# Start of the first projection: the second w_x slab loaded, split and consumed in two halves, and the first y tiles accumulated k by k

A Trainium2 kernel in raw Bass, reviewed for correctness before it was run.

## The reference

~~~python
import jax, jax.numpy as jnp
from jax import lax
import numpy as np
D_MODEL = 1024
BATCH = 1
SEQ = 512
DEPTH = 2
DEC_BATCH = 8
DEC_SEQ = 4
PAST_LEN = 2048
PAGE_SIZE = 128
N_MIXERS = 2
N_LRU_LAYERS = (DEPTH + 1) // 2
N_SWA_LAYERS = DEPTH // 2
D_RNN = D_MODEL
LRU_BLOCKS = 8
LRU_BLOCK = D_RNN // LRU_BLOCKS
CONV_W = 4
LRU_C = 8.0
N_HEADS = 16
HEAD_DIM = 64
N_KV_HEADS = 2
GROUP = N_HEADS // N_KV_HEADS
WINDOW = 128
BLK = WINDOW
QKV_DIM = (N_HEADS + 2 * N_KV_HEADS) * HEAD_DIM
D_FF = 4 * D_MODEL
ALPHA = (2.0 * DEPTH) ** 0.25
BETA = (8.0 * DEPTH) ** -0.25
LN_EPS = 1e-5
kernel_name = 'hybrid_rglru_swa_sink_decoder_step'
def layer_norm(x, g, b):
    xf = x.astype(jnp.float32)
    mu = jnp.mean(xf, axis=-1, keepdims=True)
    var = jnp.mean(jnp.square(xf - mu), axis=-1, keepdims=True)
    return ((xf - mu) * lax.rsqrt(var + LN_EPS) * g.astype(jnp.float32) + b.astype(jnp.float32)).astype(x.dtype)
def squared_relu_mlp(x, w_up, w_down):
    return jnp.square(jax.nn.relu(x @ w_up)) @ w_down
def recurrent_mixer(x, h0, conv_buf, w_x, b_x, w_y, b_y, conv_w, conv_b,
                    w_ga, b_ga, w_gi, b_gi, lam, w_out, b_out):
    B, T, _ = x.shape
    y = jax.nn.gelu(x @ w_y + b_y, approximate=True)
    u = x @ w_x + b_x
    upad = jnp.concatenate([conv_buf.astype(u.dtype), u], axis=1)
    xc = conv_b + sum(conv_w[k] * upad[:, k:k + T] for k in range(CONV_W))
    new_buf = upad[:, T:]
    xb = xc.reshape(B, T, LRU_BLOCKS, LRU_BLOCK)
    r = jax.nn.sigmoid(jnp.einsum('btni,nij->btnj', xb, w_ga) + b_ga).reshape(B, T, D_RNN)
    gi = jax.nn.sigmoid(jnp.einsum('btni,nij->btnj', xb, w_gi) + b_gi).reshape(B, T, D_RNN)
    log_a = -LRU_C * r.astype(jnp.float32) * jax.nn.softplus(-lam.astype(jnp.float32))
    a = jnp.exp(log_a)
    mult = jnp.sqrt(-jnp.expm1(2.0 * log_a))
    bterm = mult * (gi * xc).astype(jnp.float32)
    bterm = bterm.at[:, 0].add(a[:, 0] * h0.astype(jnp.float32))
    def combine(left, right):
        a1, b1 = left
        a2, b2 = right
        return a1 * a2, a2 * b1 + b2
    _, h = lax.associative_scan(combine, (a, bterm), axis=1)
    out = (h.astype(x.dtype) * y) @ w_out + b_out
    return out, h[:, -1].astype(x.dtype), new_buf
def split_qkv(x, w_qkv, b_qkv):
    B, T, _ = x.shape
    qkv = x @ w_qkv + b_qkv
    nq = N_HEADS * HEAD_DIM
    nk = N_KV_HEADS * HEAD_DIM
    q = qkv[..., :nq].reshape(B, T, N_KV_HEADS, GROUP, HEAD_DIM) * (HEAD_DIM ** -0.5)
    k = qkv[..., nq:nq + nk].reshape(B, T, N_KV_HEADS, HEAD_DIM)
    v = qkv[..., nq + nk:].reshape(B, T, N_KV_HEADS, HEAD_DIM)
    return q, k, v
def softmax_with_sink(scores, mask, sink):
    s = jnp.where(mask, scores, -jnp.inf)
    m = jnp.maximum(jnp.max(s, axis=-1, keepdims=True), sink)
    p = jnp.exp(s - m)
    return p / (jnp.sum(p, axis=-1, keepdims=True) + jnp.exp(sink - m))
def swa_prompt(x, w_qkv, b_qkv, sinks, w_o, b_o):
    B, S, _ = x.shape
    NB = S // BLK
    q, k, v = split_qkv(x, w_qkv, b_qkv)
    qb = q.reshape(B, NB, BLK, N_KV_HEADS, GROUP, HEAD_DIM)
    kb = k.reshape(B, NB, BLK, N_KV_HEADS, HEAD_DIM)
    vb = v.reshape(B, NB, BLK, N_KV_HEADS, HEAD_DIM)
    def band(t):
        prev = jnp.concatenate([jnp.zeros_like(t[:, :1]), t[:, :-1]], axis=1)
        return jnp.concatenate([prev, t], axis=2)
    kband, vband = band(kb), band(vb)
    scores = jnp.einsum('bnqkgd,bnskd->bnkgqs', qb, kband).astype(jnp.float32)
    blk0 = jnp.arange(NB)[:, None] * BLK
    qpos = blk0 + jnp.arange(BLK)[None, :]
    kpos = blk0 - BLK + jnp.arange(2 * BLK)[None, :]
    diff = qpos[:, :, None] - kpos[:, None, :]
    mask = (diff >= 0) & (diff < WINDOW) & (kpos[:, None, :] >= 0)
    sink = sinks.astype(jnp.float32).reshape(N_KV_HEADS, GROUP)[None, None, :, :, None, None]
    probs = softmax_with_sink(scores, mask[None, :, None, None], sink)
    o = jnp.einsum('bnkgqs,bnskd->bnqkgd', probs.astype(v.dtype), vband)
    out = o.reshape(B, S, N_HEADS * HEAD_DIM) @ w_o + b_o
    keep = min(WINDOW, S)
    return out, k[:, S - keep:], v[:, S - keep:]
def swa_sample(x, cache_k, cache_v, w_qkv, b_qkv, sinks, w_o, b_o):
    B, T, _ = x.shape
    w_buf = cache_k.shape[1]
    q, k, v = split_qkv(x, w_qkv, b_qkv)
    k_all = jnp.concatenate([cache_k.astype(k.dtype), k], axis=1)
    v_all = jnp.concatenate([cache_v.astype(v.dtype), v], axis=1)
    scores = jnp.einsum('bqkgd,bskd->bkgqs', q, k_all).astype(jnp.float32)
    qpos = PAST_LEN + jnp.arange(T)
    kpos = jnp.concatenate([PAST_LEN - w_buf + jnp.arange(w_buf), PAST_LEN + jnp.arange(T)])
    diff = qpos[:, None] - kpos[None, :]
    mask = (diff >= 0) & (diff < WINDOW)
    sink = sinks.astype(jnp.float32).reshape(N_KV_HEADS, GROUP)[None, :, :, None, None]
    probs = softmax_with_sink(scores, mask, sink)
    o = jnp.einsum('bkgqs,bskd->bqkgd', probs.astype(v.dtype), v_all)
    out = o.reshape(B, T, N_HEADS * HEAD_DIM) @ w_o + b_o
    return out, k_all[:, T:], v_all[:, T:]
def setup_inputs(seed: int = 0) -> dict:
    key = jax.random.key(seed)
    ks = iter(jax.random.split(key, 40))
    nrm = lambda shape, scale: jax.random.normal(next(ks), shape, jnp.float32) * scale
    w_buf = min(WINDOW, PAST_LEN)
    a0 = jax.random.uniform(next(ks), (N_LRU_LAYERS, D_RNN), jnp.float32, minval=0.9, maxval=0.999)
    return {
        'x_prompt': nrm((BATCH, SEQ, D_MODEL), 1.0),
        'x_sample': nrm((DEC_BATCH, DEC_SEQ, D_MODEL), 1.0),
        'state_lru_h': nrm((N_LRU_LAYERS, DEC_BATCH, D_RNN), 0.5),
        'state_lru_conv': nrm((N_LRU_LAYERS, DEC_BATCH, CONV_W - 1, D_RNN), 1.0),
        'cache_swa_k': nrm((N_SWA_LAYERS, DEC_BATCH, w_buf, N_KV_HEADS, HEAD_DIM), 1.0),
        'cache_swa_v': nrm((N_SWA_LAYERS, DEC_BATCH, w_buf, N_KV_HEADS, HEAD_DIM), 1.0),
        'lru_w_x': nrm((N_LRU_LAYERS, D_MODEL, D_RNN), D_MODEL ** -0.5),
        'lru_b_x': nrm((N_LRU_LAYERS, D_RNN), 0.01),
        'lru_w_y': nrm((N_LRU_LAYERS, D_MODEL, D_RNN), D_MODEL ** -0.5),
        'lru_b_y': nrm((N_LRU_LAYERS, D_RNN), 0.01),
        'lru_conv_w': nrm((N_LRU_LAYERS, CONV_W, D_RNN), CONV_W ** -0.5),
        'lru_conv_b': nrm((N_LRU_LAYERS, D_RNN), 0.01),
        'lru_w_ga': nrm((N_LRU_LAYERS, LRU_BLOCKS, LRU_BLOCK, LRU_BLOCK), LRU_BLOCK ** -0.5),
        'lru_b_ga': nrm((N_LRU_LAYERS, LRU_BLOCKS, LRU_BLOCK), 0.01),
        'lru_w_gi': nrm((N_LRU_LAYERS, LRU_BLOCKS, LRU_BLOCK, LRU_BLOCK), LRU_BLOCK ** -0.5),
        'lru_b_gi': nrm((N_LRU_LAYERS, LRU_BLOCKS, LRU_BLOCK), 0.01),
        'lru_lam': jnp.log(a0) - jnp.log1p(-a0),
        'lru_w_out': nrm((N_LRU_LAYERS, D_RNN, D_MODEL), BETA * D_RNN ** -0.5),
        'lru_b_out': nrm((N_LRU_LAYERS, D_MODEL), 0.01),
        'swa_w_qkv': nrm((N_SWA_LAYERS, D_MODEL, QKV_DIM), D_MODEL ** -0.5),
        'swa_b_qkv': nrm((N_SWA_LAYERS, QKV_DIM), 0.02),
        'swa_sinks': nrm((N_SWA_LAYERS, N_HEADS), 1.0),
        'swa_w_o': nrm((N_SWA_LAYERS, N_HEADS * HEAD_DIM, D_MODEL), BETA * (N_HEADS * HEAD_DIM) ** -0.5),
        'swa_b_o': nrm((N_SWA_LAYERS, D_MODEL), 0.01),
        'mlp_w_up': nrm((DEPTH, D_MODEL, D_FF), D_MODEL ** -0.5),
        'mlp_w_down': nrm((DEPTH, D_FF, D_MODEL), BETA * D_FF ** -0.5),
        'ln1_g': 1.0 + nrm((DEPTH, D_MODEL), 0.01),
        'ln1_b': nrm((DEPTH, D_MODEL), 0.01),
        'ln2_g': 1.0 + nrm((DEPTH, D_MODEL), 0.01),
        'ln2_b': nrm((DEPTH, D_MODEL), 0.01),
    }
def reference(x_prompt, x_sample, state_lru_h, state_lru_conv, cache_swa_k, cache_swa_v,
              lru_w_x, lru_b_x, lru_w_y, lru_b_y, lru_conv_w, lru_conv_b,
              lru_w_ga, lru_b_ga, lru_w_gi, lru_b_gi, lru_lam, lru_w_out, lru_b_out,
              swa_w_qkv, swa_b_qkv, swa_sinks, swa_w_o, swa_b_o,
              mlp_w_up, mlp_w_down, ln1_g, ln1_b, ln2_g, ln2_b):
    xp, xs = x_prompt, x_sample
    h_p, conv_p, k_p, v_p = [], [], [], []
    h_s, conv_s, k_s, v_s = [], [], [], []
    for i in range(DEPTH):
        j = i // N_MIXERS
        if i % N_MIXERS == 0:
            params = (lru_w_x[j], lru_b_x[j], lru_w_y[j], lru_b_y[j], lru_conv_w[j], lru_conv_b[j],
                      lru_w_ga[j], lru_b_ga[j], lru_w_gi[j], lru_b_gi[j], lru_lam[j],
                      lru_w_out[j], lru_b_out[j])
            h0 = jnp.zeros((xp.shape[0], D_RNN), xp.dtype)
            buf0 = jnp.zeros((xp.shape[0], CONV_W - 1, D_RNN), xp.dtype)
            mp, hp, cp = recurrent_mixer(xp, h0, buf0, *params)
            ms, hs, cs = recurrent_mixer(xs, state_lru_h[j], state_lru_conv[j], *params)
            h_p.append(hp); conv_p.append(cp); h_s.append(hs); conv_s.append(cs)
        else:
            params = (swa_w_qkv[j], swa_b_qkv[j], swa_sinks[j], swa_w_o[j], swa_b_o[j])
            mp, kp, vp = swa_prompt(xp, *params)
            ms, ks_, vs_ = swa_sample(xs, cache_swa_k[j], cache_swa_v[j], *params)
            k_p.append(kp); v_p.append(vp); k_s.append(ks_); v_s.append(vs_)
        xp = layer_norm(ALPHA * xp + mp, ln1_g[i], ln1_b[i])
        xs = layer_norm(ALPHA * xs + ms, ln1_g[i], ln1_b[i])
        xp = layer_norm(ALPHA * xp + squared_relu_mlp(xp, mlp_w_up[i], mlp_w_down[i]), ln2_g[i], ln2_b[i])
        xs = layer_norm(ALPHA * xs + squared_relu_mlp(xs, mlp_w_up[i], mlp_w_down[i]), ln2_g[i], ln2_b[i])
    return (xp, xs,
            jnp.stack(h_p), jnp.stack(conv_p), jnp.stack(k_p), jnp.stack(v_p),
            jnp.stack(h_s), jnp.stack(conv_s), jnp.stack(k_s), jnp.stack(v_s))
_drawn_inputs = setup_inputs
def setup_inputs(seed=0):
    import zlib
    import numpy as np
    out = dict(_drawn_inputs(seed))
    spreads = {}
    factors = {'lru_b_y': 21.574,
     'lru_b_ga': 24.629,
     'lru_b_gi': 8.0,
     'lru_b_out': 7.281,
     'swa_sinks': 47.957,
     'swa_b_o': 29.162,
     'ln1_g': 3.982,
     'ln1_b': 10.005,
     'ln2_g': 3.832,
     'ln2_b': 11.801,
     'swa_b_qkv': 8.0}
    for name, (base, spread) in spreads.items():
        noise = np.random.default_rng([zlib.crc32(name.encode()), seed]).standard_normal(out[name].shape)
        drawn = base * np.exp(spread * noise) if base else spread * noise
        out[name] = __import__('jax').numpy.asarray(drawn.astype(out[name].dtype))
    for name, factor in factors.items():
        out[name] = (out[name] * factor).astype(out[name].dtype)
    return out
~~~

## The kernel before

This version passed the check below.

Parts that the change does not touch are left out, as marked.

~~~python
import numpy as np
import concourse.bass as bass
from concourse import mybir
from contextlib import ExitStack
F32 = mybir.dt.float32
F32R = mybir.dt.float32r
ALU = mybir.AluOpType
ACT = mybir.ActivationFunctionType
AX = mybir.AxisListType
D = 1024
SEQ, DEC_B, DEC_T = 512, 8, 4
NS = DEC_B * DEC_T
TOK = SEQ + NS
KT = D // 128
DFF = 4 * D
CHUNKS = DFF // 512
WIN = 128
NB = SEQ // WIN
NKV, GRP, HD = 2, 8, 64
CONV = 4
ALPHA = float(4.0 ** 0.25)
EPS = 1e-5
NEG = -1.0e30
HALF = [(0, 256), (256, TOK - 256)]
HW = TOK - 256
BW = TOK // 2
BLOCK = [(0, BW), (BW, BW)]
VEC = {}
# ... lines 29 to 35 left out
NVEC = _at
# ... lines 37 to 40 left out
TILES = (0, 1, 2, 4, 5, 6, 3, 7, 8, 12, 9, 16, 13, 10, 14, 11, 15)
DEC = TILES.index(16)
PROBS = 4
SPAN = 260
STAGES = 4
WARM = 13
SLOTS = 8
BANKS = 8
H11, H22, S1, S2, H12, S4, S3, H21 = range(8)
ROUND_ORDER = (H11, H22, S1, H12, S3, S2, S4)
REST_ORDER = (H11, H22, S1, H12, S2, S4, S3)
U11, UT1, UT2, U21, UT3, UT4, U22 = UP = tuple(range(7))
D11, DT1, DT2, D22, DT3, D21, DT4 = DOWN = tuple(range(7, 14))
PLACE = {U11: 0, UT3: 0, UT1: 1, U22: 2, DT2: 2, UT2: 3, UT4: 3, DT3: 3, U21: 4, D22: 4,
         D11: 5, D21: 5, DT1: 6, DT4: 6}
BEFORE = {U11: (UT3, -1), UT3: (U11, 0), UT1: (UT1, -1), U22: (DT2, -1), DT2: (U22, 0), UT2: (DT3, -1), UT4: (UT2, 0),
          DT3: (UT4, 0), U21: (D22, -1), D22: (U21, 0), D11: (D21, -1), D21: (D11, 0), DT1: (DT4, -1), DT4: (DT1, 0)}
FIRST = (U11, UT1, U22, UT2)
ROUND_WEIGHT = ((D11, 0), (U21, 0), (UT3, 0), (UT4, 0), (DT1, 0), (D22, 0), (U11, 1), (DT2, 0), (DT3, 0), (D21, 0),
                (UT1, 1), (DT4, 0), (U22, 1), (UT2, 1))
REST_WEIGHT = ((D11, 0), (U21, 0), (UT3, 0), (UT4, 0), (DT1, 0), (D22, 0), (U11, 1), (DT2, 0), (DT3, 0), (UT1, 1),
               (D21, 0), (DT4, 0), (U22, 1), (UT2, 1))
SPLITS = len(ROUND_WEIGHT)
SLAB_AFTER = (U11, UT1, U22, UT2)
KEEP_ORDER = ((0, 0), (0, 1), (2, 0), (2, 1), (4, 0), (4, 1), (5, 1))
COMBINE_ORDER = (U21, UT1, U22)
RECTIFY_ORDER = (H11, H22, H12)
SQUARE_ORDER = (H11, H22, H21, H12)
SETTLE_ORDER = ((0, 0), (0, 1), (1, 1), (1, 0), (2, 0), (2, 1), (3, 0), (3, 1), (4, 0), (4, 1), (5, 1), (5, 0),
                (6, 0), (6, 1))
SUM_ORDER = (S1, S3, S2, S4)
def build(nc, xp_t, xs_t, vec, w_y, w_x, w_ga, w_gi, w_out, w_qkv, w_o, w_up, w_down,
          ck_t, cache_k, cache_v, y_t, small, k_p, v_p, k_s, v_s):
    ctx = ExitStack()
    with ctx:
# ... lines 76 to 160 left out
        q_a = place("q_a", [128, 4, SEQ], F32, t_at["m_hi"])
        q_b = place("q_b", [128, 4, SEQ], F32, t_at["m_lo"])
        probs = place("probs", [128, PROBS, 4, SPAN], F32, t_at["sq"])
        sqt_late = place("sqt_late", [128, 2, HW], F32, t_at["z"] + 8 * HW)
        probs_t = place("probs_t", [128, 2, 2, 512], F32, t_at["gate_hi"])
        stat = place("stat", [128, 4, 8, 4], F32, t_at["xc_lo"])
        rows16 = place("rows16", [128, 2, 2, HD], F32, t_at["xc_lo"] + 512)
        fin = place("fin", [96, 12], F32, t_at["u"])
        diag = place("diag", [96, 3, 96], F32, t_at["u"] + 64)
        q_s = place("q_s", [128, DEC_B, KT, DEC_T], F32, t_at["xc_hi"])
        assert t_at["sq"] + PROBS * 16 * SPAN <= nc.sbuf_usable_end
        def q_tile(i):
            return (q_a if i < 4 else q_b)[:, i % 4, :]
        bank = ctx.enter_context(nc.psum_tensor("bank", [128, BANKS, 512], F32))
        def sem(name):
            return ctx.enter_context(nc.semaphore(name))
        s_vec = sem("vec_loaded")
        s_xa = [sem(f"x_half_a_loaded_{k}") for k in range(4)]
        s_xb = sem("x_half_b_loaded")
        s_arrived = [sem(f"slab_arrived_{i}") for i in range(STAGES)]
        s_whi, s_wlo = sem("slab_hi_done"), sem("slab_lo_done")
        s_unit = sem("unit_done")
        s_evA, s_evV = sem("read_by_scalar"), sem("read_by_vector")
        s_xhi, s_xlo, s_res0 = sem("x_hi_done"), sem("x_lo_done"), sem("residual_ready")
        s_const = sem("constants_ready")
        s_sp, s_spe = sem("softplus_in"), sem("softplus_exp")
        s_dv = sem("derived_ready")
        s_halo, s_conv = sem("halo_ready"), sem("conv_done")
        s_xchi, s_xclo = sem("xc_hi_done"), sem("xc_lo_done")
        s_root, s_gated = sem("root_ready"), sem("gated_ready")
        s_scan, s_p = sem("scan_done"), sem("product_ready")
        s_phi, s_plo = sem("product_hi_done"), sem("product_lo_done")
        s_gelu = sem("last_gelu_done")
        s_sqt, s_s1, s_s2 = sem("square_ready"), sem("sum_added"), sem("square_added")
        s_redhi, s_redlo, s_ones = sem("sum_hi_done"), sem("sum_lo_done"), sem("ones_rounded")
        s_var, s_std = sem("variance_ready"), sem("deviation_ready")
        s_xhat, s_y, s_ylo, s_res = sem("normed"), sem("y_ready"), sem("y_lo_done"), sem("residual_done")
        s_yout = [sem("y_out_even"), sem("y_out_odd")]
        s_hhi, s_hsq, s_hlo = sem("hidden_hi"), sem("hidden_sq"), sem("hidden_lo")
        s_xu, s_xd = sem("up_chain_base_arrived"), sem("down_chain_base_arrived")
        s_yin, s_zin = sem("corner_block_arrived"), sem("side_block_arrived")
        s_base, s_first = sem("first_chunk_base_arrived"), sem("first_chunk_added")
        s_ux, s_dx = sem("up_chain_added"), sem("down_chain_added")
# ... lines 204 to 286 left out
        PV, FILL, TRANS, SCORE = ab[0], ab[1], ab[2:4], (ab[4:6], ab[6:8])
# ... lines 288 to 297 left out
        SPLIT_SUMS = ((1, 0), (1, 1), (2, 0), (3, 0))
# ... lines 299 to 301 left out
            return sum(1 for r in reader[:n] if r == who)
        yv, xv, ov, qv, pv = (w.rearrange("(k p) c -> p k c", p=128) for w in (w_y, w_x, w_out, w_qkv, w_o))
        def quad(view, g, j):
            return view[:, 2 * j:2 * j + 2, 512 * g:512 * g + 512]
        job_at = {}
        jobs = []
        ring = [0]
        loads = [0] * STAGES
        turn = [0]
        where = []
        emptied = {}
        def arrive(k=1):
            st = turn[0] % STAGES
            turn[0] += 1
            loads[st] += 16 * k
            return st, loads[st]
        def plan_jobs(name, kinds):
            job_at[name] = (len(jobs), ring[0])
            for k in kinds:
                st = turn[0] % STAGES
                emptied[len(jobs)] = last_on.get(st)
                where.append(arrive(2 if k == "g" else 1))
                last_on[st] = len(jobs)
                jobs.append((k, ring[0]))
                ring[0] += k == "w"
        last_on = {}
        round_at, rest_at = {}, {}
        up_slab_at = [[], []]
        def plan_mlp_jobs(l):
            job_at[("mlp", l)] = (len(jobs), ring[0])
            j0, w0 = job_at[("mlp", l)]
            st0 = turn[0] % STAGES
            plan_jobs(("chunk", l, 0), "w" * 8)
            for k, (c, w) in enumerate([(1, w) for w in FIRST]):
                round_at[(l, c, w)] = rest_at[(l, c, w)] = len(jobs) + k
            start = len(jobs) + len(FIRST)
            for c in range(1, CHUNKS - 1):
                for table, at in ((ROUND_WEIGHT, round_at), (REST_WEIGHT, rest_at)):
                    for k, (w, ahead) in enumerate(table):
                        end = c + ahead == CHUNKS - 1
                        at[(l, c + ahead, SLAB_AFTER.index(w) if end else w)] = start + k
                start += SPLITS
            while len(jobs) < start:
# ... lines 345 to 476 left out
        def mixed(o, dst):
            T = TILES[o]
# ... lines 479 to 497 left out
        def _(sp):
            def put(st, src):
                n = int(np.prod(src.shape[1:]))
                dst = stage[:, st, 0:n]
                if len(src.shape) == 3:
                    dst = dst.rearrange("p (k c) -> p k c", k=src.shape[1])
                sp.dma_start(dst, src).then_inc(s_arrived[st], 16)
            def load(j, src):
                if emptied[j] is not None:
                    sp.wait_ge(s_wlo, emptied[j] + 1)
                put(where[j][0], src)
            def load_pair(name, view, c, jj=0):
# ... lines 510 to 514 left out
            def bring(l, c, k, on, src, after):
                sp.wait_ge(*after)
                sp.dma_start(raw_of(l, c, k), src).then_inc(on, 16)
            def load_around(l, c, i=0):
                last = c == CHUNKS - 2
# ... lines 520 to 535 left out
            def bring_slab(l, k):
                c = CHUNKS - 2
                sp.wait_ge(*(split_done(l, c, UT4), split_done(l, c + 1, 0), split_done(l, c + 1, 1), split_done(l, c, DT3))[k])
                st = up_slab_at[l][k][0]
                sp.dma_start(stage[:, st, :], up_quad(l, c + 1, k)).then_inc(s_arrived[st], 16)
            def load_mlp(l):
                j0, j7 = slabs_of(l, 0), slabs_of(l, CHUNKS - 1)
# ... lines 543 to 545 left out
                    load(j0 + 4 + k, down_slab(l, 0, k))
                bring(l, 1, UT1, s_xu, up_block(l, 1, 0, 0), (s_wlo, j0 + 5))
                sp.wait_ge(s_unit, mark[("ln", 2 * l, 0)] + 2)
                sp.dma_start(first_raw[:, :], up_block(l, 1, 0, 0)).then_inc(s_base, 16)
                bring(l, 1, U22, s_yin, up_block(l, 1, 1, 1), (s_wlo, j0 + 6))
                bring(l, 1, U21, s_zin, up_block(l, 1, 1, 0), (s_wlo, j0 + 7))
                bring(l, 1, U11, s_xd, up_block(l, 1, 0, 0), (s_wlo, j0 + 8))
                bring(l, 1, D11, s_xd, down_block(l, 1, 0, 0), split_done(l, 1, U11))
                load_around(l, 1)
                for c in range(2, CHUNKS - 1):
                    load_around(l, c)
                for k in range(4):
                    load(j7 + 4 + k, down_slab(l, CHUNKS - 1, k))
            def load_x(k):
                sp.dma_start(acc[:, 2 * k:2 * k + 2, 0:256],
                             xp_t[256 * k:256 * k + 256, 0:256].rearrange("(k p) t -> p k t", p=128))\
                    .then_inc(s_xa[k], 16)
            load_x(0)
            load(0, xv[:, 0:4, 0:256])
            for k in (1, 2):
                load_x(k)
            load(1, xv[:, 4:8, 0:256])
            load_x(3)
            load_pair(("pair", 0), yv, 0, 2)
            for p in range(4):
                if p == 0:
                    sp.dma_start(acc[:, :, 256:512],
                                 xp_t[:, 256:512].rearrange("(k p) t -> p k t", p=128)).then_inc(s_xb, 16)
                    sp.dma_start(acc[:, :, 512:TOK], xs_t.rearrange("(k p) t -> p k t", p=128)).then_inc(s_xb, 16)
                else:
                    load_pair(("pair", p), xv, 256 * p)
                    load_pair(("pair", p), yv, 256 * p, 2)
                j = job_at[("gates", p)][0]
                sp.wait_ge(s_wlo, emptied[j] + 1)
                st = where[j][0]
                dst = stage[:, st, 0:512].rearrange("p (b g c) -> p b g c", b=2, g=2)
                for n, w in enumerate((w_ga, w_gi)):
                    sp.dma_start(dst[:, :, n, :], w[2 * p:2 * p + 2].rearrange("b i j -> i b j"))\
                      .then_inc(s_arrived[st], 16)
            for g in range(2):
                load_quad(("o", 0, g), ov, g)
            load_mlp(0)
            for g in range(2):
                load_quad(("qkv", g), qv, g)
            load_pair(("qkv", 2), qv, 1024)
            load_quad(("o", 1, 0), pv, 0)
            sp.wait_ge(s_tokc, 3)
            sp.dma_start(k_p, k_tok[:, :]).then_inc(s_kv_kept, 16)
            sp.dma_start(v_p, v_tok[:, NB - 1, :]).then_inc(s_kv_kept, 16)
            for n, dst in ((0, k_s), (1, v_s)):
                for b in range(DEC_B):
# ... lines 597 to 601 left out
            for k in range(KT):
                sp.wait_ge(s_yout[k % 2], k // 2 + 1)
                sp.dma_start(y_t[128 * k:128 * k + 128, c0:c0 + n], acc[:, k, c0:c0 + n]).then_inc(s_out, 16)
            c0, n = HALF[1]
            for t in range(4):
                sp.wait_ge(s_yout[0], 4 + t + 1)
                sp.wait_ge(*((s_yout[1], 4 + t + 1) if t < 2 else (s_yfin, t - 1)))
                sp.dma_start(y_t[256 * t:256 * t + 256, c0:c0 + n].rearrange("(k p) c -> p k c", p=128),
                             acc[:, 2 * t:2 * t + 2, c0:c0 + n]).then_inc(s_out, 16)
            sp.wait_ge(s_out, 16 * (KT + 4))
            sp.wait_ge(s_kept, 16 * 3)
            sp.wait_ge(s_kv_kept, 16 * (2 + 2 * DEC_B))
        def split_targets(j):
            kind, w = jobs[j]
# ... lines 616 to 621 left out
        def _(act):
            A = nc.scalar.activation
# ... lines 624 to 628 left out
            def split(js):
                for j in js:
                    hi, _, raw = split_targets(j)
                    kind, w = jobs[j]
                    act.wait_ge(s_arrived[where[j][0]], where[j][1])
                    if kind == "w" and w >= SLOTS:
                        act.wait_ge(*free_at[w - SLOTS])
                    if kind == "g" and j >= 14:
                        act.wait_ge(s_unit, mark[("gate", 2 * ((j - 4) // 5) - 3)] + 4)
                    A(hi, raw, ACT.Copy).then_inc(s_whi, 1)
            def split_in(l, c, k, i=0):
                act.wait_ge(*raw_ready(l, c, k, i))
                act.wait_ge(*slot_free(l, c, k, i))
                A(w_hi[:, slot_of(l, k), :], raw_of(l, c, k), ACT.Copy).then_inc(s_whi, 1)
            def slab_in(l, k):
                st, count = up_slab_at[l][k]
                w = job_at[("chunk", l, CHUNKS - 1)][1] + k
                act.wait_ge(s_arrived[st], count)
                act.wait_ge(*free_at[w - SLOTS])
                A(w_hi[:, w % SLOTS, :], stage[:, st, :], ACT.Copy).then_inc(s_whi, 1)
            def unit(n):
                act.wait_ge(s_unit, n + 1)
                return bank[:, bank_of(n), :]
            def x_split(h, ks=range(4)):
                c0, n = HALF[h]
                for k in ks:
                    if h == 0:
                        act.wait_ge(s_xa[k], 16)
                    elif k == 0:
                        act.wait_ge(s_xb, 32)
                    A(x_hi[:, 2 * k:2 * k + 2, c0:c0 + n], acc[:, 2 * k:2 * k + 2, c0:c0 + n], ACT.Copy)\
                        .then_inc(s_xhi, 1)
            x_split(0, [0])
            late = VEC["sinks"][0]
            act.dma_start(vecs[:, 0:late], vec[:, 0:late]).then_inc(s_vec, 16)
            split([0])
            x_split(0, [1, 2])
            split([1])
            x_split(0, [3])
            split([2, 3])
            act.wait_ge(s_vec, 16)
            act.dma_start(vecs[:, late:NVEC], vec[:, late:NVEC]).then_inc(s_vec, 16)
            def chain_gates(s):
                p, (_, n) = s // 2, HALF[s % 2]
                m0 = mark[("gate", s)]
                if s >= 1:
                    act.wait_ge(s_p, s)
                for t in range(2):
                    m = 2 * p + t
                    A(th_r[:, t, :n], unit(m0 + 2 * t)[:, :n], ACT.Tanh, bias=dv[:, 0, m:m + 1], scale=0.5)\
                        .then_inc(s_evA, 1)
                    A(th_g[:, t, :n], unit(m0 + 2 * t + 1)[:, :n], ACT.Tanh, bias=dv[:, 1, m:m + 1], scale=0.5)\
                        .then_inc(s_evA, 1)
                act.wait_ge(s_evA, read_by(m0 + 4, "A"))
            def chain_decay(s):
                p, (_, n) = s // 2, HALF[s % 2]
                for t in range(2):
                    m = 2 * p + t
                    last = ordered(A(decay[:, t, :n], th_r[:, t, :n], ACT.Exp, bias=dv[:, 2, m:m + 1],
                                     scale=dv[:, 2, m:m + 1]))
                act.wait_ge(s_seqA, last)
# ... lines 690 to 698 left out
            def chain_hi(s):
                p, (c0, n) = s // 2, HALF[s % 2]
                act.wait_ge(s_p, s + 1)
                A(m_hi[:, 2 * p:2 * p + 2, c0:c0 + n], z[:, s % 2, :, :n], ACT.Copy).then_inc(s_phi, 1)
            def copy_u(s, t):
                p, h = s // 2, s % 2
# ... lines 705 to 717 left out
            for s in range(8):
# ... lines 719 to 746 left out
                if s >= 1:
                    act.wait_ge(s_unit, mark[("gate", s - 1)] + 4)
                A(xc_hi[:, :, :n], xc[s % 2][:, :, :n], ACT.Copy).then_inc(s_xchi, 1)
                if s == 7:
                    break
# ... lines 752 to 780 left out
            def norm_stats(L, h):
# ... lines 782 to 784 left out
                if idx:
                    act.wait_ge(s_xhat, 4 * idx)
                A(mean[:, :n], unit(m0)[:, :n], ACT.Copy).then_inc(s_evA, 1)
                act.wait_ge(s_var, idx + 1)
                A(rstd[:, :n], msq[:, :n], ACT.Sqrt).then_inc(s_std, 1)
            def sum_hi(L, h, part):
# ... lines 791 to 793 left out
                if no >= 2:
                    act.wait_ge(s_unit, mark[("ln", *SPLIT_SUMS[no // 2 - 1])] + part + 1)
                    act.wait_ge(s_redlo, no - 1)
                A(red_hi[:, part, :n], sums[h][part][:, :n], ACT.Copy).then_inc(s_redhi, 1)
            def norm_apply(L, h, beside=lambda t: None):
                c0, n = HALF[h]
# ... lines 800 to 831 left out
            def up(l, q, c=0):
# ... lines 833 to 839 left out
                A(m_hi[:, q % 4, c0:c0 + n], relu[:, q % 2, :n], ACT.Square).then_inc(s_hhi, 1)
            def token_sum(l, n, hi, raw):
                act.wait_ge(s_ssum, 4 * l + n)
                A(hi, raw, ACT.Copy).then_inc(s_shi, 1)
            def keep(l, c, i, j, t, b, dst, sign=1.0):
                act.wait_ge(*up_done(l, c, j, t, i))
                A(dst, bank[:, turned(l, b + t), 0:dst.shape[1]], ACT.Copy, scale=sign).then_inc(s_keep, 1)
            def rectify(l, c, i, k, h):
                act.wait_ge(*combined(l, c, {H11: U21, H22: UT1, H12: U22}[k], i))
# ... lines 849 to 858 left out
            def part_hi(l, c, i, k):
                act.wait_ge(*summed(l, c, k, i))
                A(parts_of[l][k][0][:, :, :], raw_part(k), ACT.Copy).then_inc(s_ghi, 1)
            def chunk(l, c, i=0):
                first, last = c == 1, c == CHUNKS - 2
# ... lines 864 to 917 left out
            def scale_residual(l, h):
# ... lines 919 to 923 left out
                for t in range(4):
                    a = acc[:, 2 * t:2 * t + 2, c0:c0 + n]
                    A(a, a, ACT.Copy, scale=ALPHA).then_inc(s_scaled, 1)
            def mlp(l):
                j0, j7 = slabs_of(l, 0), slabs_of(l, CHUNKS - 1)
                L = 2 * l + 1
# ... lines 930 to 1018 left out
            def take_mixed(o):
                act.wait_ge(s_pv, o + 1 + with_next(o))
                dst, src = mixed(o, x_hi)
                A(dst, src, ACT.Copy).then_inc(s_ohi, 1)
            qkv(0, 1, [0])
            exponentials(0)
# ... lines 1025 to 1028 left out
            act.wait_ge(s_tok, 1)
            A(v_tok[:, :, :], bank[:, TRANS[0], :].rearrange("p (n d) -> p n d", n=NB), ACT.Copy).then_inc(s_tokc, 1)
            act.wait_ge(s_tok, 2)
            A(k_tok[:, :], bank[:, TRANS[1], 0:128], ACT.Copy).then_inc(s_tokc, 1)
            A(kv_new[:, :, :], bank[0:NS, TRANS[1], 128:384].rearrange("p (n d) -> p n d", n=2), ACT.Copy)\
                .then_inc(s_tokc, 1)
# ... lines 1035 to 1046 left out
            for o in range(2, 17):
# ... lines 1048 to 1056 left out
                if o == DEC:
                    act.wait_ge(s_rows, 1)
                    A(rows16[:, :, :, :], bank[:, PV, 256:512].rearrange("p (v b d) -> p v b d", v=2, b=2),
                      ACT.Copy).then_inc(s_rowsc, 1)
                for v in mixed_now(o):
                    take_mixed(v)
# ... lines 1063 to 1075 left out
        def _(dve):
# ... lines 1077 to 1082 left out
            def split(js):
                for j in js:
                    hi, lo, raw = split_targets(j)
                    dve.wait_ge(s_whi, j + 1)
                    vt.tensor_tensor(lo, raw, hi.bitcast(F32), ALU.subtract).then_inc(s_wlo, 1)
            def split_in(l, c, k, i=0):
                s = slot_of(l, k)
                dve.wait_ge(s_whi, i * SPLITS + (round_at[(l, c, k)] + 1))
                vt.tensor_tensor(w_lo[:, s, :], raw_of(l, c, k), w_hi[:, s, :].bitcast(F32), ALU.subtract)\
                    .then_inc(s_wlo, 1)
            def slab_in(l, k):
                st, s = up_slab_at[l][k][0], (job_at[("chunk", l, CHUNKS - 1)][1] + k) % SLOTS
                dve.wait_ge(s_whi, round_at[(l, CHUNKS - 1, k)] + 1)
                vt.tensor_tensor(w_lo[:, s, :], stage[:, st, :], w_hi[:, s, :].bitcast(F32), ALU.subtract)\
                    .then_inc(s_wlo, 1)
            def first_block(k):
                return x_hi[:, k:k + 4, 0:BW].bitcast(F32), x_lo[:, k:k + 4, 0:BW].bitcast(F32)
            def token_sums_12(l):
                hi, lo = first_block(0)
                dve.wait_ge(s_y, 8 * (4 * l + 1) + 8)
                vt.tensor_tensor(raw_a[:, :, :], acc[:, 0:4, BW:TOK], acc[:, 4:8, BW:TOK], ALU.subtract).then_inc(s_ssum, 1)
                dve.wait_ge(s_ylo, 8 * (4 * l + 1) + 8)
                dve.wait_ge(s_ssum, 4 * l + 1)
                ordered(vt.tensor_tensor(raw_b[:, :, :], raw_a[:, :, :], hi, ALU.subtract))
                vt.tensor_tensor(raw_b[:, :, :], raw_b[:, :, :], lo, ALU.subtract).then_inc(s_ssum, 1)
            def token_sum_3(l, part):
                hi, lo = first_block(0)
                if part == 0:
                    dve.wait_ge(s_slo, 4 * l + 1)
                    seq[0] += 1
                    vt.tensor_tensor(raw_a[:, :, :], hi, acc[:, 0:4, BW:TOK], ALU.subtract).then_inc(s_seqV, 1)
                else:
                    dve.wait_ge(s_seqV, seq[0])
                    vt.tensor_tensor(raw_a[:, :, :], raw_a[:, :, :], lo, ALU.add).then_inc(s_ssum, 1)
            def token_sum_4(l):
                hi, lo = first_block(4)
                dve.wait_ge(s_slo, 4 * l + 2)
                ordered(vt.tensor_tensor(raw_b[:, :, :], hi, raw_b[:, :, :], ALU.add))
                vt.tensor_tensor(raw_b[:, :, :], raw_b[:, :, :], lo, ALU.add).then_inc(s_ssum, 1)
            def token_lo(l, n, lo, hi, raw):
                dve.wait_ge(s_shi, 4 * l + n)
                vt.tensor_tensor(lo, raw, hi.bitcast(F32), ALU.subtract).then_inc(s_slo, 1)
            def unit(n):
                dve.wait_ge(s_unit, n + 1)
                return bank[:, bank_of(n), :]
            def x_split(h, ks=range(4)):
                c0, n = HALF[h]
                for k in ks:
                    dve.wait_ge(s_xhi, 4 * h + k + 1)
                    vt.tensor_tensor(x_lo[:, 2 * k:2 * k + 2, c0:c0 + n], acc[:, 2 * k:2 * k + 2, c0:c0 + n],
                                     x_hi[:, 2 * k:2 * k + 2, c0:c0 + n].bitcast(F32), ALU.subtract).then_inc(s_xlo, 1)
            vt.memset(ones[:, :], 1.0 / D).then_inc(s_const, 1)
            vt.memset(tiny[:, 6, :], 0.0).then_inc(s_hsq, 2)
            vt.memset(tiny[:, 7, :], 0.0).then_inc(s_hlo, 2)
            x_split(0, [0])
            split([0])
            x_split(0, [1, 2])
            split([1])
            x_split(0, [3])
            split([2, 3])
            def derive_in():
                lam = V("lam", 0, KT)
                ordered(vt.tensor_scalar(tiny[:, 0, :], lam, -1.0, None, ALU.mult))
                vt.tensor_tensor(tiny[:, 1, :], tiny[:, 0, :], lam, ALU.max).then_inc(s_sp, 1)
                vt.tensor_scalar(dv[:, 0, :], V("b_ga", 0, KT), 0.5, None, ALU.mult)
                vt.tensor_scalar(dv[:, 1, :], V("b_gi", 0, KT), 0.5, None, ALU.mult)
                vt.tensor_scalar(dv[:, 4, :], V("b_qkv", 2, KT), HD ** -0.5, None, ALU.mult)
            e, zz, z2, f = (tiny[:, k, :] for k in (2, 3, 4, 5))
            def derive_series():
                dve.wait_ge(s_spe, 1)
                ordered(vt.tensor_scalar(zz, e, 2.0, None, ALU.add))
                ordered(vt.reciprocal(z2, zz))
                ordered(vt.tensor_tensor(zz, e, z2, ALU.mult))
                ordered(vt.tensor_tensor(z2, zz, zz, ALU.mult))
                ordered(vt.tensor_scalar(f, z2, 1.0 / 15.0, None, ALU.mult))
                ordered(vt.scalar_tensor_tensor(f, f, 1.0 / 13, z2, ALU.add, ALU.mult))
            def derive():
                for k in (11, 9, 7, 5, 3):
                    ordered(vt.scalar_tensor_tensor(f, f, 1.0 / k, z2, ALU.add, ALU.mult))
                ordered(vt.scalar_tensor_tensor(f, f, 1.0, zz, ALU.add, ALU.mult))
                ordered(vt.tensor_scalar(f, f, 2.0, None, ALU.mult))
# ... lines 1164 to 1227 left out
            def product_lo(s):
                p, (c0, n) = s // 2, HALF[s % 2]
                dve.wait_ge(s_phi, s + 1)
                vt.tensor_tensor(m_lo[:, 2 * p:2 * p + 2, c0:c0 + n], z[:, s % 2, :, :n],
                                 m_hi[:, 2 * p:2 * p + 2, c0:c0 + n].bitcast(F32), ALU.subtract).then_inc(s_plo, 1)
            halo(0)
            dve.wait_ge(s_vec, 16)
# ... lines 1235 to 1316 left out
            def norm_stats(L, h):
# ... lines 1318 to 1321 left out
                ordered(vt.tensor_tensor(msq[:, :n], mean[:, :n], mean[:, :n], ALU.mult))
                vt.tensor_tensor(msq[:, :n], unit(m0 + 1)[:, :n], msq[:, :n], ALU.subtract).then_inc(s_evV, 1)
                dve.wait_ge(s_evV, read_by(m0 + 2, "V"))
                vt.tensor_scalar(msq[:, :n], msq[:, :n], 0.0, EPS, ALU.max, ALU.add).then_inc(s_var, 1)
            def sum_lo(L, h, part):
# ... lines 1327 to 1331 left out
                vt.tensor_tensor(red_lo[:, part, :n], sums[h][part][:, :n], red_hi[:, part, :n].bitcast(F32),
                                 ALU.subtract).then_inc(s_redlo, 1)
            def norm_apply(L, h, after_low=lambda t: None, after_mult=lambda t: None, after_centre=lambda: None,
                           after_root=lambda: None):
# ... lines 1336 to 1347 left out
                for t in range(4):
                    seq[0] += 1
                    vt.tensor_tensor(pair(acc, t), pair(acc, t), wide(mean), ALU.subtract).then_inc(s_seqV, 1)
                after_centre()
                dve.wait_ge(s_std, idx + 1)
# ... lines 1353 to 1500 left out
            def mlp(l):
                j0, j7 = slabs_of(l, 0), slabs_of(l, CHUNKS - 1)
                L = 2 * l + 1
# ... lines 1504 to 1587 left out
            def mask_max(o):
                T = TILES[o]
# ... lines 1590 to 1691 left out
        def _(pool):
# ... lines 1693 to 1702 left out
            def low_product(s):
                p, (c0, n) = s // 2, HALF[s % 2]
                pool.wait_ge(s_phi, s + 1)
                pt.tensor_tensor(m_lo[:, 2 * p:2 * p + 2, c0:c0 + n], z[:, s % 2, :, :n],
                                 m_hi[:, 2 * p:2 * p + 2, c0:c0 + n].bitcast(F32), ALU.subtract).then_inc(s_plo, 1)
            pool.wait_ge(s_xchi, 2)
            residual0(0, range(6, 8))
# ... lines 1710 to 1766 left out
            def mlp(l):
                L = 2 * l + 1
# ... lines 1769 to 1786 left out
            all_sums(0)
            pool.wait_ge(s_wlo, slabs_of(0, CHUNKS - 1) + 8)
            pool.wait_ge(*up_done(0, CHUNKS - 2, 6, 1))
            pool.dma_start(kc_t[:, :, :], ck_t).then_inc(s_cache, 16)
# ... lines 1791 to 1801 left out
            def slab_lo(j):
                hi, lo, raw = split_targets(j)
                pool.wait_ge(s_whi, j + 1)
                pool.wait_ge(s_wlo, j)
                pt.tensor_tensor(lo, raw, hi.bitcast(F32), ALU.subtract).then_inc(s_wlo, 1)
            oj = job_at[("o", 1, 0)][0]
            normalise(0)
# ... lines 1809 to 1824 left out
        def _(pe):
# ... lines 1826 to 1831 left out
            def product(n, width, pieces, gate={}):
# ... lines 1833 to 1840 left out
                ins.then_inc(s_unit, 1)
            def slab(w0, k, off):
                s = (w0 + k) % SLOTS
                return w_hi[:, s, off:off + 128], w_lo[:, s, off:off + 128]
            def act_cols(hi, lo, k, h):
                c0, n = HALF[h]
                return hi[:, k, c0:c0 + n], lo[:, k, c0:c0 + n]
            def pair_unit(n, w0, t, h):
                free_bank(n)
                product(n, HALF[h][1], [(*slab(w0, k // 4, 256 * (k % 4) + 128 * t), *act_cols(x_hi, x_lo, k, h))
                                        for k in range(KT)])
            def quad_pieces(w0, t, h, hi=x_hi, lo=x_lo):
                return [(*slab(w0, k // 2, 512 * (k % 2) + 128 * t), *act_cols(hi, lo, k, h)) for k in range(KT)]
            def down_pieces(w0, m, h):
                return [(*slab(w0, k, 128 * m), *act_cols(m_hi, m_lo, k, h)) for k in range(4)]
            def gates(s):
                p, h = s // 2, s % 2
                n = HALF[h][1]
                pe.wait_ge(s_wlo, job_at[("gates", p)][0] + 1)
                pe.wait_ge(s_xclo, s + 1)
                for t in range(2):
# ... lines 1862 to 1867 left out
            def norm_sums(L, h):
# ... lines 1869 to 1884 left out
                mm(bank[:, (n0 + 1) % BANKS, :n], ones[:, :], sums[h][1][:, :n], start=True, stop=True)\
                    .then_inc(s_unit, 1)
            def group_by_k(ns, h, pieces_of, ready, middle=None):
                width = HALF[h][1]
                for n in ns:
# ... lines 1890 to 1920 left out
                        if middle and (k, t) == (early, tile):
                            middle()
                for t in range(4):
                    for k in range(4, KT):
                        if t == 0:
                            for on in ready(k):
                                pe.wait_ge(*on)
                        step(t, k)
                        if middle and t == 0 and k == early:
                            middle()
            pe.wait_ge(s_const, 1)
            for _ in range(WARM):
                mm(bank[:, BANKS - 1, 0:128], ones[:, :], ones[:, :], start=True, stop=True)
            for s in range(8):
                p, h = s // 2, s % 2
                j, w0 = job_at[("pair", p)]
                if s == 0:
                    def pieces0(t):
                        return [(*slab(w0, k // 4, 256 * (k % 4) + 128 * t), *act_cols(x_hi, x_lo, k, 0))
                                for k in range(KT)]
                    group_by_k(range(2), 0, pieces0,
                               lambda k: ((s_xlo, k // 2 + 1), (s_wlo, k // 4 + 1)))
                else:
                    if s == 1:
                        pe.wait_ge(s_xlo, 8)
                    pe.wait_ge(s_wlo, j + 2)
                    for t in range(2):
                        pair_unit(mark[("x", s)] + t, w0, t, h)
                if s:
                    gates(s - 1)
                pe.wait_ge(s_wlo, j + 4)
                for t in range(2):
                    pair_unit(mark[("y", s)] + t, w0 + 2, t, h)
            def one_step(n0, t, k, h, pieces_of):
                wh, wl, xh, xl = pieces_of(t)[k]
                out = bank[:, (n0 + t) % BANKS, :HALF[h][1]]
                mm(out, wh, xh, start=(k == 0), stop=False)
                mm(out, wh, xl, start=False, stop=False)
                ins = mm(out, wl, xh, start=False, stop=(k == KT - 1))
                if k == KT - 1:
                    ins.then_inc(s_unit, 1)
            def two_tiles(n0, pieces_of):
                for t in range(2):
                    free_bank(n0 + t)
                    for k in range(KT - 2):
                        one_step(n0, t, k, 1, pieces_of)
                pe.wait_ge(s_plo, 8)
                for t in range(2):
                    for k in range(KT - 2, KT):
                        one_step(n0, t, k, 1, pieces_of)
            def first_tiles(n0, j, pieces_of):
                def step(t, k):
                    one_step(n0, t, k, 0, pieces_of)
                for pair in ((0, 1), (2, 3)):
                    for t in pair:
                        free_bank(n0 + t)
                    for k in range(KT - 2):
                        pe.wait_ge(s_wlo, j + 1 + k // 2)
                        pe.wait_ge(s_plo, 2 * (k // 2) + 1)
                        for t in pair:
                            step(t, k)
                gates(7)
                pe.wait_ge(s_wlo, j + 4)
                pe.wait_ge(s_plo, 7)
                for t in range(4):
                    for k in range(KT - 2, KT):
                        step(t, k)
            def late_tile(m):
                j, w0 = job_at[("o", 1, m // 4)]
                n0 = unit_of("o", 2, 0, m)
                pe.wait_ge(s_wlo, j + 4)
                pe.wait_ge(s_olo, 8)
                free_bank(n0)
                product(n0, HALF[0][1], quad_pieces(w0, m % 4, 0))
            def project(l):
                L = 2 * l
# ... lines 1997 to 2022 left out
            def down(l, c, h, w0):
# ... lines 2024 to 2027 left out
                for k in range(4):
                    pe.wait_ge(s_hlo, t0 + k + 1)
                    if h == 0:
                        pe.wait_ge(s_wlo, slabs_of(l, c) + 5 + k)
                    for m in range(4):
                        wh, wl, xh, xl = down_pieces(w0 + 4, m, h)[k]
# ... lines 2034 to 2186 left out
            def values(o):
                T = TILES[o]
# ... lines 2189 to 2327 left out
def kernel(x_prompt, x_sample, state_lru_h, state_lru_conv, cache_swa_k, cache_swa_v,
# ... lines 2329 to 2393 left out
    args = [nc.dram_tensor(k, v.shape, mybir.dt.from_np(v.dtype), kind="ExternalInput").ap()
            for k, v in arrays.items()]
    args += [nc.dram_tensor(k, s, F32, kind="ExternalOutput").ap() for k, s in outs.items()]
# ... lines 2397 to 2408 left out
~~~

## The change

The change shortens the wait before the first matmuls. The second slab of `w_x` arrives as two half-slab transfers with `load_x(3)` between them, and ScalarE and VectorE split each half into hi and lo parts as it lands. TensorE can start k = 4 and 5 on the first half, signalled through the new `s_mhi`/`s_mlo`, while the second half is still coming. The first two y units are also accumulated k by k, so they start on slab 2 before slab 3 is split, and the load of `vecs` is issued after the first slab's split.

~~~diff
--- before.py
+++ after.py
@@ -178,8 +178,9 @@
         s_xa = [sem(f"x_half_a_loaded_{k}") for k in range(4)]
         s_xb = sem("x_half_b_loaded")
         s_arrived = [sem(f"slab_arrived_{i}") for i in range(STAGES)]
         s_whi, s_wlo = sem("slab_hi_done"), sem("slab_lo_done")
+        s_mhi, s_mlo = sem("half_of_second_slab_hi_done"), sem("half_of_second_slab_lo_done")
         s_unit = sem("unit_done")
         s_evA, s_evV = sem("read_by_scalar"), sem("read_by_vector")
         s_xhi, s_xlo, s_res0 = sem("x_hi_done"), sem("x_lo_done"), sem("residual_ready")
         s_const = sem("constants_ready")
@@ -319,9 +320,9 @@
             job_at[name] = (len(jobs), ring[0])
             for k in kinds:
                 st = turn[0] % STAGES
                 emptied[len(jobs)] = last_on.get(st)
-                where.append(arrive(2 if k == "g" else 1))
+                where.append(arrive(2 if k == "g" or len(jobs) == 1 else 1))
                 last_on[st] = len(jobs)
                 jobs.append((k, ring[0]))
                 ring[0] += k == "w"
         last_on = {}
@@ -563,10 +564,14 @@
             load_x(0)
             load(0, xv[:, 0:4, 0:256])
             for k in (1, 2):
                 load_x(k)
-            load(1, xv[:, 4:8, 0:256])
-            load_x(3)
+            for k in (4, 6):
+                at = 256 * (k - 4)
+                sp.dma_start(stage[:, where[1][0], at:at + 512].rearrange("p (k c) -> p k c", k=2), xv[:, k:k + 2, 0:256])\
+                    .then_inc(s_arrived[where[1][0]], 16)
+                if k == 4:
+                    load_x(3)
             load_pair(("pair", 0), yv, 0, 2)
             for p in range(4):
                 if p == 0:
                     sp.dma_start(acc[:, :, 256:512],
@@ -659,13 +664,17 @@
                     A(x_hi[:, 2 * k:2 * k + 2, c0:c0 + n], acc[:, 2 * k:2 * k + 2, c0:c0 + n], ACT.Copy)\
                         .then_inc(s_xhi, 1)
             x_split(0, [0])
             late = VEC["sinks"][0]
+            split([0])
             act.dma_start(vecs[:, 0:late], vec[:, 0:late]).then_inc(s_vec, 16)
-            split([0])
             x_split(0, [1, 2])
-            split([1])
+            st, count = where[1]
+            act.wait_ge(s_arrived[st], count - 16)
+            A(w_hi[:, 1, 0:512], stage[:, st, 0:512], ACT.Copy).then_inc(s_mhi, 1)
             x_split(0, [3])
+            act.wait_ge(s_arrived[st], count)
+            A(w_hi[:, 1, 512:1024], stage[:, st, 512:1024], ACT.Copy).then_inc(s_whi, 1)
             split([2, 3])
             act.wait_ge(s_vec, 16)
             act.dma_start(vecs[:, late:NVEC], vec[:, late:NVEC]).then_inc(s_vec, 16)
             def chain_gates(s):
@@ -1136,10 +1145,16 @@
             vt.memset(tiny[:, 7, :], 0.0).then_inc(s_hlo, 2)
             x_split(0, [0])
             split([0])
             x_split(0, [1, 2])
-            split([1])
+            raw = stage[:, where[1][0], :]
+            dve.wait_ge(s_mhi, 1)
+            vt.tensor_tensor(w_lo[:, 1, 0:512], raw[:, 0:512], w_hi[:, 1, 0:512].bitcast(F32), ALU.subtract)\
+                .then_inc(s_mlo, 1)
             x_split(0, [3])
+            dve.wait_ge(s_whi, 2)
+            vt.tensor_tensor(w_lo[:, 1, 512:1024], raw[:, 512:1024], w_hi[:, 1, 512:1024].bitcast(F32), ALU.subtract)\
+                .then_inc(s_wlo, 1)
             split([2, 3])
             def derive_in():
                 lam = V("lam", 0, KT)
                 ordered(vt.tensor_scalar(tiny[:, 0, :], lam, -1.0, None, ALU.mult))
@@ -1938,17 +1953,23 @@
                     def pieces0(t):
                         return [(*slab(w0, k // 4, 256 * (k % 4) + 128 * t), *act_cols(x_hi, x_lo, k, 0))
                                 for k in range(KT)]
                     group_by_k(range(2), 0, pieces0,
-                               lambda k: ((s_xlo, k // 2 + 1), (s_wlo, k // 4 + 1)))
+                               lambda k: ((s_xlo, k // 2 + 1), (s_mlo, 1) if k in (4, 5) else (s_wlo, k // 4 + 1)))
                 else:
                     if s == 1:
                         pe.wait_ge(s_xlo, 8)
                     pe.wait_ge(s_wlo, j + 2)
                     for t in range(2):
                         pair_unit(mark[("x", s)] + t, w0, t, h)
                 if s:
                     gates(s - 1)
+                if s == 0:
+                    def pieces1(t):
+                        return [(*slab(w0 + 2, k // 4, 256 * (k % 4) + 128 * t), *act_cols(x_hi, x_lo, k, 0))
+                                for k in range(KT)]
+                    group_by_k(range(mark[("y", 0)], mark[("y", 0)] + 2), 0, pieces1, lambda k: ((s_wlo, j + 3 + k // 4),))
+                    continue
                 pe.wait_ge(s_wlo, j + 4)
                 for t in range(2):
                     pair_unit(mark[("y", s)] + t, w0 + 2, t, h)
             def one_step(n0, t, k, h, pieces_of):
~~~

## The check

The check is the build for the chip, then a run in the instruction-level simulator with its race detector on. The run must end, and the outputs must be finite and agree with the reference within bounds. The ways it can end:

A. it passes
B. a data race: two accesses to the same memory (SBUF, PSUM or DRAM) that nothing orders, a PSUM bank conflict among them
C. a semaphore race: a wait that different increments can meet, or an increment or clear that is not ordered with a wait and can change what the wait sees
D. deadlock or hang: instructions wait on each other for ever, whether the build finds the cycle, the simulator stops, or the run times out
E. NaN or inf turns up in an output or on the way
F. wrong values: finite, but they differ from the reference by more than the check allows
G. a read of memory that was never written or still holds another tile's data, or an access out of bounds
H. the build refuses the kernel: no space, an operand or instruction that the hardware rules do not allow, or a check of the builder such as low-precision accumulation
I. the chip stops the program with an error

## The review, before the run

**Least trusted: the half-way wait on `s_arrived[1]`.**
- `arrive(2 ...)` makes `where[1] == (1, 32)`. SP issues the transfer for k = 4, then `load_x(3)`, then the transfer for k = 6. Both slab transfers do `.then_inc(s_arrived[where[1][0]], 16)`, and SP waits for nothing between them.
- ScalarE then runs `act.wait_ge(s_arrived[st], count - 16)`, a wait for 16, and reads `stage[:, st, 0:512]`.
- Two transfers in flight feed one semaphore, and the wait asks for half the total. The Trainium skill's page "DMA: Bandwidth & Descriptors" says each transfer's 16 is built from separate engine completions, and that transfers on one queue are not ordered in completion. It names this sharing as a hazard.
- So 16 can be reached by a mix such as 10 + 6, with the first half not fully landed. Nothing else orders the first transfer before this read. `load_x(3)` in between uses `s_xa[3]` and gives no ordering.
- The older code avoids this pattern. `s_xa` is four semaphores, one per transfer. The second `vecs` load is issued only after `act.wait_ge(s_vec, 16)`. Each later `load` into a stage waits on `s_wlo` for the earlier user. `s_xb` and the "g" jobs do share a semaphore, but they are waited on only at the full count.
- The later wait for `count` = 32 is sound, because both transfers must be complete.

**Counts.**
- `len(jobs) == 1` holds only while job 1 is planned. Later counts on stage 1 continue from 32, since `loads` carries the total.
- `s_whi`: job 0 gives 1 and the second half gives 2, so `split([2, 3])` still matches `j + 1`.
- `s_wlo`: 1, then 2 from the second half. The first half increments only `s_mlo`, so later thresholds do not move.
- `s_mhi` and `s_mlo` are incremented once each and waited on at 1.

**Split data.**
- VectorE waits `s_mhi` for columns 0:512 and `s_whi >= 2` for 512:1024. TensorE waits `s_mlo` for k = 4 and 5, and `s_wlo >= 2` for k = 6 and 7.
- The slab offset `256 * (k % 4) + 128 * t` puts k = 4, 5 in 0:512 and k = 6, 7 in the rest. This agrees with `at = 256 * (k - 4)`.
- The conditional in the `ready` lambda is the tuple's second element, so the `s_xlo` wait is kept.

**Reuse of stage 1.** The next load waits for `s_wlo >= 2`. That increment comes from VectorE's second half, after its first-half read in program order and after both ScalarE reads. Safe.

**The y units.** `pieces1` reads slabs `w0 + 2` and `w0 + 3`. It waits 3 for k < 4 and 4 for k >= 4, the positions of jobs 2 and 3. All of half 0 of `x_lo` was already waited for in the x pass. `continue` skips only the old y loop and its wait, and `gates` does not run at s = 0. The two units go to different banks, so their open groups do not clear each other's written-bits. The part of `group_by_k` that handles banks is not shown, but the x pass already uses it the same way.

**Deadlock.** SP issues all these transfers without waiting. ScalarE's and VectorE's new orders agree: x part 0, slab 0, x parts 1 and 2, first half, x part 3, second half. No cycle. Delaying the `vecs` load past `split([0])` leaves its wait in place.

**Shapes and numerics.** Each half is 2 × 256 = 512 columns. The hi/lo arithmetic is the same, only cut in two. Two more semaphores are a small addition.

The values may well come out right if the simulator happens to complete the transfers in order. The race detector should still object to a wait at 16 that either transfer's increments can satisfy.

A 0.13, B 0.09, C 0.71, D 0.02, E 0.01, F 0.01, G 0.02, H 0.01, I 0.00

Forecast: C.

## The result

The version failed with a semaphore race.

~~~text
SemaphoreRace: Activation (I-528) waits for semaphore $107 slab_arrived_1 >= 16, which can be met by SP (I-155) (incremented it to 16) and also by SP (I-157) (incremented it to 32): on hardware the wait may pass after either.
~~~

## The repair

A later version passed the same check. Against the failing version:

~~~diff
--- before.py
+++ after.py
@@ -173,18 +173,19 @@
             return (q_a if i < 4 else q_b)[:, i % 4, :]
         bank = ctx.enter_context(nc.psum_tensor("bank", [128, BANKS, 512], F32))
         def sem(name):
             return ctx.enter_context(nc.semaphore(name))
         s_vec = sem("vec_loaded")
         s_xa = [sem(f"x_half_a_loaded_{k}") for k in range(4)]
         s_xb = sem("x_half_b_loaded")
         s_arrived = [sem(f"slab_arrived_{i}") for i in range(STAGES)]
         s_whi, s_wlo = sem("slab_hi_done"), sem("slab_lo_done")
+        s_marrived = sem("half_of_second_slab_arrived")
         s_mhi, s_mlo = sem("half_of_second_slab_hi_done"), sem("half_of_second_slab_lo_done")
         s_unit = sem("unit_done")
         s_evA, s_evV = sem("read_by_scalar"), sem("read_by_vector")
         s_xhi, s_xlo, s_res0 = sem("x_hi_done"), sem("x_lo_done"), sem("residual_ready")
         s_const = sem("constants_ready")
         s_sp, s_spe = sem("softplus_in"), sem("softplus_exp")
         s_dv = sem("derived_ready")
         s_halo, s_conv = sem("halo_ready"), sem("conv_done")
         s_xchi, s_xclo = sem("xc_hi_done"), sem("xc_lo_done")
@@ -315,19 +316,19 @@
             st = turn[0] % STAGES
             turn[0] += 1
             loads[st] += 16 * k
             return st, loads[st]
         def plan_jobs(name, kinds):
             job_at[name] = (len(jobs), ring[0])
             for k in kinds:
                 st = turn[0] % STAGES
                 emptied[len(jobs)] = last_on.get(st)
-                where.append(arrive(2 if k == "g" or len(jobs) == 1 else 1))
+                where.append(arrive(2 if k == "g" else 1))
                 last_on[st] = len(jobs)
                 jobs.append((k, ring[0]))
                 ring[0] += k == "w"
         last_on = {}
         round_at, rest_at = {}, {}
         up_slab_at = [[], []]
         def plan_mlp_jobs(l):
             job_at[("mlp", l)] = (len(jobs), ring[0])
             j0, w0 = job_at[("mlp", l)]
@@ -562,19 +563,19 @@
                              xp_t[256 * k:256 * k + 256, 0:256].rearrange("(k p) t -> p k t", p=128))\
                     .then_inc(s_xa[k], 16)
             load_x(0)
             load(0, xv[:, 0:4, 0:256])
             for k in (1, 2):
                 load_x(k)
             for k in (4, 6):
                 at = 256 * (k - 4)
                 sp.dma_start(stage[:, where[1][0], at:at + 512].rearrange("p (k c) -> p k c", k=2), xv[:, k:k + 2, 0:256])\
-                    .then_inc(s_arrived[where[1][0]], 16)
+                    .then_inc(s_marrived if k == 4 else s_arrived[where[1][0]], 16)
                 if k == 4:
                     load_x(3)
             load_pair(("pair", 0), yv, 0, 2)
             for p in range(4):
                 if p == 0:
                     sp.dma_start(acc[:, :, 256:512],
                                  xp_t[:, 256:512].rearrange("(k p) t -> p k t", p=128)).then_inc(s_xb, 16)
                     sp.dma_start(acc[:, :, 512:TOK], xs_t.rearrange("(k p) t -> p k t", p=128)).then_inc(s_xb, 16)
                 else:
@@ -663,19 +664,19 @@
                         act.wait_ge(s_xb, 32)
                     A(x_hi[:, 2 * k:2 * k + 2, c0:c0 + n], acc[:, 2 * k:2 * k + 2, c0:c0 + n], ACT.Copy)\
                         .then_inc(s_xhi, 1)
             x_split(0, [0])
             late = VEC["sinks"][0]
             split([0])
             act.dma_start(vecs[:, 0:late], vec[:, 0:late]).then_inc(s_vec, 16)
             x_split(0, [1, 2])
             st, count = where[1]
-            act.wait_ge(s_arrived[st], count - 16)
+            act.wait_ge(s_marrived, 16)
             A(w_hi[:, 1, 0:512], stage[:, st, 0:512], ACT.Copy).then_inc(s_mhi, 1)
             x_split(0, [3])
             act.wait_ge(s_arrived[st], count)
             A(w_hi[:, 1, 512:1024], stage[:, st, 512:1024], ACT.Copy).then_inc(s_whi, 1)
             split([2, 3])
             act.wait_ge(s_vec, 16)
             act.dma_start(vecs[:, late:NVEC], vec[:, late:NVEC]).then_inc(s_vec, 16)
             def chain_gates(s):
                 p, (_, n) = s // 2, HALF[s % 2]
~~~

## Which parts matter

Each of these was run through the same check:

- only the part of the repair at lines 182 to 182 (from `s_mhi, s_mlo = sem("half_of_second_slab_hi_done"), sem("half_of_second`) of the failing version: failed with a semaphore race, as before
- only the part of the repair at lines 324 to 324 (from `where.append(arrive(2 if k == "g" or len(jobs) == 1 else 1))`) of the failing version: failed with a data race ("RaceCondition: Single-core race (core 0) / READ(stage_51) without proper synchronization with prior op WRITE(stage_51) that updates slab_arrived_1 to 16, but this READ only waited on slab_arrived_1 >= 0. The prior op is SDMA packets on HWDGE queue of SP (qSPDynamicHW) engines 0,1,2,3,4,5,6,7,8,9,10,11,12,13,14,15 (#4 on engine 0). / Prior Instruction I-155 :  SP DMACopy out=[dt.float32@stage_51_set+1024:[[4096, 128], [256, 2], [1, 256]]] in=[dt.float32@w_x_set+524288:[[1024, 128], [131072, 2], [1, 256]]] queue=qSPDynamicHW mode=Copy oob_is_err=True cce_o")
- the repair without its part at lines 324 to 324 (from `where.append(arrive(2 if k == "g" or len(jobs) == 1 else 1))`) of the failing version: deadlocked ("DeadlockException: Deadlock detected! / simulate(): machine quiescent with 32 timeline(s) still parked — deadlock: /   core 0 I-166: parked on SemWait { wait: SyncWait { sync_type: semaphore, id: 111, ant_name: Some("slab_lo_done"), wait_mode: sem_ge_imm, wait_value: Some(2), wait_reg: None }, receive_overhead_ns: 0 }")
- the repair without its part at lines 571 to 571 (from `.then_inc(s_arrived[where[1][0]], 16)`) of the failing version: deadlocked ("DeadlockException: Deadlock detected! / simulate(): machine quiescent with 34 timeline(s) still parked — deadlock: /   core 0 I-166: parked on SemWait { wait: SyncWait { sync_type: semaphore, id: 111, ant_name: Some("slab_lo_done"), wait_mode: sem_ge_imm, wait_value: Some(2), wait_reg: None }, receive_overhead_ns: 0 }")
- the repair without its part at lines 672 to 672 (from `act.wait_ge(s_arrived[st], count - 16)`) of the failing version: failed with a data race ("RaceCondition: Single-core race (core 0) / READ(stage_51) without proper synchronization with prior op WRITE(stage_51) that updates half_of_second_slab_arrived to 16, but this READ only waited on half_of_second_slab_arrived >= 0. The prior op is SDMA packets on HWDGE queue of SP (qSPDynamicHW) engines 0,1,2,3,4,5,6,7,8,9,10,11,12,13,14,15 (#4 on engine 0). / Prior Instruction I-155 :  SP DMACopy out=[dt.float32@stage_51_set+1024:[[4096, 128], [256, 2], [1, 256]]] in=[dt.float32@w_x_set+524288:[[1024, 128], [131072, 2], [1, 256]]] queue=qSPDynamicHW mode=")

## Why

`where[1]` is `(1, 32)`, because `arrive(2 if k == "g" or len(jobs) == 1 else 1)` counts two transfers of 16 for job 1 on stage 1. SP issues the k = 4 half, then `load_x(3)`, then the k = 6 half. Both halves end in `.then_inc(s_arrived[where[1][0]], 16)`, and SP waits for nothing between them.

ScalarE, after `x_split(0, [1, 2])`, runs `act.wait_ge(s_arrived[st], count - 16)`. That is a wait for 16 on a semaphore that two unordered transfers are raising. The message says exactly this: Activation's wait for `slab_arrived_1 >= 16` can be met by I-155, which brought it to 16, and also by I-157, which brought it to 32. I-155 is the first half: the data-race messages give its target as stage offset 1024 and its source as `w_x` offset 524288, which is row 512, so k = 4. I-157 is then the k = 6 half.

So the wait does not say which half has landed. ScalarE then reads `stage[:, st, 0:512]`, the first half.

**The repair.** The first half gets its own semaphore, `s_marrived`, and `arrive` counts job 1 once again. At these two waits each semaphore has one transfer in flight, and the wait asks for that transfer's full 16. The next load into stage 1 raises `s_arrived[1]` further, but `load` makes SP wait on `s_wlo` first, until VectorE has split the second half. This is a cure. The read of the first half is ordered after the transfer that writes it.

**The runs show that the edits at lines 324, 571 and 672 belong together:**
- The declaration alone changes nothing: the same semaphore race.
- The count at line 324 alone turns `count - 16` into 0. The read then waits for nothing, and the checker reports a data race against I-155.
- Everything but line 672 fails in the same way: the read still waits for 0, this time against I-155 raising `half_of_second_slab_arrived`.
- Everything but line 571 deadlocks. No transfer raises `s_marrived`, so ScalarE stays at its wait before the first-half copy. The second-half copy comes later in its stream, so `s_whi` does not reach 2, VectorE does not split the second half, and `s_wlo` does not reach 2.
- Everything but line 324 deadlocks too. ScalarE gets past the first half, then waits for 32 on `s_arrived[1]`, which only one transfer of 16 has raised. The next load into stage 1 stands later in SP's stream, behind a wait for `s_wlo >= 2`. That value comes from VectorE's second-half split, which needs ScalarE's copy. The cycle closes.

Both deadlock messages show a wait on `slab_lo_done` for 2. They do not name the engine; SP's next load into stage 1 and TensorE's k = 6 step both wait for that value.

The moved `vecs` load, the split of the second slab into `s_mhi`/`s_mlo` and the k-by-k y units are not changed by the repair, and the version that passed keeps them.

The evidence does not settle whether the simulated values of the failing version were right. The check stopped at the race.

## On a chip

It could do harm on a chip. The Trainium skill's page "DMA: Bandwidth & Descriptors" says each participating engine adds its own +1, so a count of 16 can mix completions of both transfers, and it reports stale partitions in one trn2 test program whose in-flight transfers shared a semaphore. ScalarE could then split stale bytes of the first half and feed wrong weights to the first x units; this was not run on a chip.

## The review in hindsight

The forecast was right. The deciding step was to compute `where[1] == (1, 32)`, notice that SP waits for nothing between the two half-slab transfers, and set `count - 16` against the two increments: "a wait for 16" with "Two transfers in flight feed one semaphore". Comparing it with the code's own habits strengthened it: one semaphore per transfer in `s_xa`, and shared ones such as `s_xb` waited on only at the full count.

The review also separated the sound wait at 32 from the faulty one at 16, and it cleared the y units and the split bookkeeping. The later version that passed keeps both.

## What to carry to other kernels

When a transfer is cut into pieces that are in flight together so that a consumer can start early, give each piece whose arrival is waited for separately its own semaphore. A wait below the full count of a semaphore that several in-flight transfers raise need not say which one has landed; check that such a wait asks for the full count of all of them. When moving one piece to a new semaphore, change the planned count, the increment and the wait together. In the runs above, leaving out any one of these gave a data race or a deadlock.
